# Layer 0 attention: the top-k mask for the even head of each pair is added to the Toeplitz bias on VectorE instead of entering PSUM by an identity matmul

A Trainium2 kernel in raw Bass, reviewed for correctness before it was run.

## The reference

~~~python
import math
import jax, jax.numpy as jnp
from jax import lax
import numpy as np
D_MODEL = 1024
BATCH = 1
SEQ = 512
DEPTH = 2
CHUNK = 64
N_MIXERS = 3
Q_BLOCK = 128
EPS = 1e-6
ROPE_THETA = 10000.0
NEG = -1e30
H_A = 16
DH_A = 64
H_IDX = 8
D_IDX = 64
D_IDX_ROPE = 32
TOPK_MAX = 256
T5_BUCKETS = 32
T5_MAX_DIST = 128
A_IN = 3 * H_A * DH_A + H_IDX * D_IDX + D_IDX + H_IDX
H_B = 16
Q_LORA = 256
KV_LORA = 128
QK_NOPE = 64
QK_ROPE = 32
V_DIM = 64
B_DOWN = Q_LORA + KV_LORA + QK_ROPE
H_C = 16
DH_C = 64
LEFT_CHUNKS = 8
REL_MAX_PAST = 128
REL_SPAN = REL_MAX_PAST + CHUNK
D_FF = 2816
CONV_W = 3
N_A = (DEPTH + 2) // N_MIXERS
N_B = (DEPTH + 1) // N_MIXERS
N_C = DEPTH // N_MIXERS
kernel_name = 'hybrid_chunk_causal_dsa_mla_band_convffn'
def rms_norm(x, g):
    xf = x.astype(jnp.float32)
    y = xf * lax.rsqrt(jnp.mean(xf * xf, axis=-1, keepdims=True) + EPS)
    return (y * g.astype(jnp.float32)).astype(x.dtype)
def rope_tables(seq, dim, dtype):
    inv = 1.0 / (ROPE_THETA ** (jnp.arange(0, dim, 2, dtype=jnp.float32) / dim))
    ang = jnp.arange(seq, dtype=jnp.float32)[:, None] * inv[None, :]
    return jnp.cos(ang).astype(dtype), jnp.sin(ang).astype(dtype)
def rope_tail(x, n_rot, cos, sin):
    xp, xr = x[..., :-n_rot], x[..., -n_rot:]
    x1, x2 = jnp.split(xr, 2, axis=-1)
    rot = jnp.concatenate([x1 * cos - x2 * sin, x1 * sin + x2 * cos], axis=-1)
    return jnp.concatenate([xp, rot], axis=-1)
def t5_bucket(rel):
    nb = T5_BUCKETS // 2
    max_exact = nb // 2
    n = jnp.abs(rel)
    large = max_exact + (jnp.log(jnp.maximum(n, 1).astype(jnp.float32) / max_exact)
                         / math.log(T5_MAX_DIST / max_exact) * (nb - max_exact)).astype(jnp.int32)
    large = jnp.minimum(large, nb - 1)
    return jnp.where(rel > 0, nb, 0) + jnp.where(n < max_exact, n, large)
def chunk_limit(pos):
    return (pos // CHUNK + 1) * CHUNK
def mixer_a(h, w_in, q_g, k_g, kidx_g, w_out, t5_bias):
    B, S, _ = h.shape
    topk = min(TOPK_MAX, S // 4)
    hd = H_A * DH_A
    q, k, v, qi, ki, wi = jnp.split(
        h @ w_in, [hd, 2 * hd, 3 * hd, 3 * hd + H_IDX * D_IDX, 3 * hd + H_IDX * D_IDX + D_IDX], axis=-1)
    q = rms_norm(q.reshape(B, S, H_A, DH_A), q_g)
    k = rms_norm(k.reshape(B, S, H_A, DH_A), k_g)
    v = v.reshape(B, S, H_A, DH_A)
    cos, sin = rope_tables(S, D_IDX_ROPE, h.dtype)
    qi = rope_tail(qi.reshape(B, S, H_IDX, D_IDX), D_IDX_ROPE, cos[:, None, :], sin[:, None, :])
    ki = rope_tail(rms_norm(ki, kidx_g), D_IDX_ROPE, cos, sin)
    pos = jnp.arange(S, dtype=jnp.int32)
    gather = jax.vmap(lambda arr, ib: arr[ib])
    def block(i):
        t0 = i * Q_BLOCK
        qb = lax.dynamic_slice_in_dim(q, t0, Q_BLOCK, axis=1)
        qib = lax.dynamic_slice_in_dim(qi, t0, Q_BLOCK, axis=1)
        wib = lax.dynamic_slice_in_dim(wi, t0, Q_BLOCK, axis=1)
        tq = t0 + jnp.arange(Q_BLOCK, dtype=jnp.int32)
        lim = chunk_limit(tq)
        sc = jnp.einsum('bqhd,bsd->bqhs', qib, ki).astype(jnp.float32) * (D_IDX ** -0.5)
        score = jnp.einsum('bqhs,bqh->bqs', jax.nn.relu(sc), wib.astype(jnp.float32)) * (H_IDX ** -0.5)
        score = jnp.where((pos[None, :] < lim[:, None])[None], score, -jnp.inf)
        _, idx = lax.top_k(score, topk)
        valid = idx < lim[None, :, None]
        ks = gather(k, idx)
        vs = gather(v, idx)
        logits = jnp.einsum('bqhd,bqkhd->bhqk', qb, ks).astype(jnp.float32) * (DH_A ** -0.5)
        bias = t5_bias[t5_bucket(idx - tq[None, :, None])]
        logits = logits + jnp.transpose(bias, (0, 3, 1, 2)).astype(jnp.float32)
        logits = jnp.where(valid[:, None], logits, NEG)
        p = jax.nn.softmax(logits, axis=-1).astype(vs.dtype)
        return jnp.einsum('bhqk,bqkhd->bqhd', p, vs)
    out = lax.map(block, jnp.arange(S // Q_BLOCK))
    out = jnp.transpose(out, (1, 0, 2, 3, 4)).reshape(B, S, hd)
    return out @ w_out
def mixer_b(h, w_down, qa_g, kva_g, w_uq, w_ukv, q_g, k_g, w_out):
    B, S, _ = h.shape
    cq, ckv, kr = jnp.split(h @ w_down, [Q_LORA, Q_LORA + KV_LORA], axis=-1)
    q = (rms_norm(cq, qa_g) @ w_uq).reshape(B, S, H_B, QK_NOPE + QK_ROPE)
    kv = (rms_norm(ckv, kva_g) @ w_ukv).reshape(B, S, H_B, QK_NOPE + V_DIM)
    k_nope, v = kv[..., :QK_NOPE], kv[..., QK_NOPE:]
    k = jnp.concatenate([k_nope, jnp.broadcast_to(kr[:, :, None, :], (B, S, H_B, QK_ROPE))], axis=-1)
    cos, sin = rope_tables(S, QK_ROPE, h.dtype)
    q = rope_tail(rms_norm(q, q_g), QK_ROPE, cos[:, None, :], sin[:, None, :])
    k = rope_tail(rms_norm(k, k_g), QK_ROPE, cos[:, None, :], sin[:, None, :])
    pos = jnp.arange(S, dtype=jnp.int32)
    scale = (QK_NOPE + QK_ROPE) ** -0.5
    def block(i):
        t0 = i * Q_BLOCK
        qb = lax.dynamic_slice_in_dim(q, t0, Q_BLOCK, axis=1)
        lim = chunk_limit(t0 + jnp.arange(Q_BLOCK, dtype=jnp.int32))
        logits = jnp.einsum('bqhd,bshd->bhqs', qb, k).astype(jnp.float32) * scale
        logits = jnp.where((pos[None, :] < lim[:, None])[None, None], logits, NEG)
        p = jax.nn.softmax(logits, axis=-1).astype(v.dtype)
        return jnp.einsum('bhqs,bshd->bqhd', p, v)
    out = lax.map(block, jnp.arange(S // Q_BLOCK))
    out = jnp.transpose(out, (1, 0, 2, 3, 4)).reshape(B, S, H_B * V_DIM)
    return out @ w_out
def mixer_c(h, w_in, q_g, k_g, rel_bias, w_out):
    B, S, _ = h.shape
    q, k, v = jnp.split(h @ w_in, 3, axis=-1)
    q = rms_norm(q.reshape(B, S, H_C, DH_C), q_g)
    k = rms_norm(k.reshape(B, S, H_C, DH_C), k_g)
    v = v.reshape(B, S, H_C, DH_C)
    pad = LEFT_CHUNKS * CHUNK
    band = pad + CHUNK
    kp = jnp.pad(k, ((0, 0), (pad, 0), (0, 0), (0, 0)))
    vp = jnp.pad(v, ((0, 0), (pad, 0), (0, 0), (0, 0)))
    qi = jnp.arange(CHUNK, dtype=jnp.int32)
    kj = jnp.arange(band, dtype=jnp.int32)
    dist = qi[:, None] - kj[None, :] + pad
    bias = rel_bias[:, jnp.clip(dist, -(CHUNK - 1), REL_MAX_PAST) + CHUNK - 1].astype(jnp.float32)
    scale = DH_C ** -0.5
    def chunk(c):
        t0 = c * CHUNK
        qc = lax.dynamic_slice_in_dim(q, t0, CHUNK, axis=1)
        kc = lax.dynamic_slice_in_dim(kp, t0, band, axis=1)
        vc = lax.dynamic_slice_in_dim(vp, t0, band, axis=1)
        key_ok = (t0 - pad + kj) >= 0
        logits = jnp.einsum('bqhd,bkhd->bhqk', qc, kc).astype(jnp.float32) * scale + bias
        logits = jnp.where(key_ok[None, None, None, :], logits, NEG)
        p = jax.nn.softmax(logits, axis=-1).astype(vc.dtype)
        return jnp.einsum('bhqk,bkhd->bqhd', p, vc)
    out = lax.map(chunk, jnp.arange(S // CHUNK))
    out = jnp.transpose(out, (1, 0, 2, 3, 4)).reshape(B, S, H_C * DH_C)
    return out @ w_out
def conv_ffn(h, w_up, conv_w, conv_b, w_down):
    S = h.shape[1]
    u = h @ w_up
    up = jnp.pad(u, ((0, 0), (CONV_W - 1, 0), (0, 0)))
    u = conv_b + sum(conv_w[j] * up[:, j:j + S] for j in range(CONV_W))
    gate, val = jnp.split(u, 2, axis=-1)
    return (jax.nn.silu(gate) * val) @ w_down
def setup_inputs(seed: int = 0) -> dict:
    key = jax.random.key(seed)
    ks = iter(jax.random.split(key, 32))
    f32 = jnp.float32
    def dense(shape, fan_in):
        return jax.random.normal(next(ks), shape, f32) * fan_in ** -0.5
    def gain(shape):
        return 1.0 + 0.05 * jax.random.normal(next(ks), shape, f32)
    def small(shape, s):
        return s * jax.random.normal(next(ks), shape, f32)
    return {
        'x': jax.random.normal(next(ks), (BATCH, SEQ, D_MODEL), f32),
        'norm_mix': gain((DEPTH, D_MODEL)),
        'norm_ffn': gain((DEPTH, D_MODEL)),
        't5_bias': small((T5_BUCKETS, H_A), 0.5),
        'a_w_in': dense((N_A, D_MODEL, A_IN), D_MODEL),
        'a_q_norm': gain((N_A, DH_A)),
        'a_k_norm': gain((N_A, DH_A)),
        'a_kidx_norm': gain((N_A, D_IDX)),
        'a_w_out': dense((N_A, H_A * DH_A, D_MODEL), H_A * DH_A),
        'b_w_down': dense((N_B, D_MODEL, B_DOWN), D_MODEL),
        'b_q_a_norm': gain((N_B, Q_LORA)),
        'b_kv_a_norm': gain((N_B, KV_LORA)),
        'b_w_uq': dense((N_B, Q_LORA, H_B * (QK_NOPE + QK_ROPE)), Q_LORA),
        'b_w_ukv': dense((N_B, KV_LORA, H_B * (QK_NOPE + V_DIM)), KV_LORA),
        'b_q_norm': gain((N_B, QK_NOPE + QK_ROPE)),
        'b_k_norm': gain((N_B, QK_NOPE + QK_ROPE)),
        'b_w_out': dense((N_B, H_B * V_DIM, D_MODEL), H_B * V_DIM),
        'c_w_in': dense((N_C, D_MODEL, 3 * H_C * DH_C), D_MODEL),
        'c_q_norm': gain((N_C, DH_C)),
        'c_k_norm': gain((N_C, DH_C)),
        'c_rel_bias': small((N_C, H_C, REL_SPAN), 0.5),
        'c_w_out': dense((N_C, H_C * DH_C, D_MODEL), H_C * DH_C),
        'f_w_up': dense((DEPTH, D_MODEL, 2 * D_FF), D_MODEL),
        'f_conv_w': dense((DEPTH, CONV_W, 2 * D_FF), CONV_W),
        'f_conv_b': small((DEPTH, 2 * D_FF), 0.01),
        'f_w_down': dense((DEPTH, D_FF, D_MODEL), D_FF),
    }
def reference(x, norm_mix, norm_ffn, t5_bias,
              a_w_in, a_q_norm, a_k_norm, a_kidx_norm, a_w_out,
              b_w_down, b_q_a_norm, b_kv_a_norm, b_w_uq, b_w_ukv, b_q_norm, b_k_norm, b_w_out,
              c_w_in, c_q_norm, c_k_norm, c_rel_bias, c_w_out,
              f_w_up, f_conv_w, f_conv_b, f_w_down):
    for layer in range(DEPTH):
        h = rms_norm(x, norm_mix[layer])
        kind = layer % N_MIXERS
        j = layer // N_MIXERS
        if kind == 0:
            m = mixer_a(h, a_w_in[j], a_q_norm[j], a_k_norm[j], a_kidx_norm[j], a_w_out[j], t5_bias)
        elif kind == 1:
            m = mixer_b(h, b_w_down[j], b_q_a_norm[j], b_kv_a_norm[j], b_w_uq[j], b_w_ukv[j],
                        b_q_norm[j], b_k_norm[j], b_w_out[j])
        else:
            m = mixer_c(h, c_w_in[j], c_q_norm[j], c_k_norm[j], c_rel_bias[j], c_w_out[j])
        x = x + m
        x = x + conv_ffn(rms_norm(x, norm_ffn[layer]), f_w_up[layer], f_conv_w[layer],
                         f_conv_b[layer], f_w_down[layer])
    return x
_drawn_inputs = setup_inputs
def setup_inputs(seed=0):
    import zlib
    import numpy as np
    out = dict(_drawn_inputs(seed))
    spreads = {}
    factors = {'a_q_norm': 5.39,
     'a_k_norm': 5.29,
     'b_q_a_norm': 8.0,
     'b_kv_a_norm': 5.328,
     'b_q_norm': 8.0,
     'b_k_norm': 8.0,
     'f_conv_b': 5.37}
    for name, (base, spread) in spreads.items():
        noise = np.random.default_rng([zlib.crc32(name.encode()), seed]).standard_normal(out[name].shape)
        drawn = base * np.exp(spread * noise) if base else spread * noise
        out[name] = __import__('jax').numpy.asarray(drawn.astype(out[name].dtype))
    for name, factor in factors.items():
        out[name] = (out[name] * factor).astype(out[name].dtype)
    return out
~~~

## The kernel before

This version passed the check below.

Parts that the change does not touch are left out, as marked.

~~~python
from contextlib import ExitStack
import numpy as np
import concourse.bass as bass
from concourse import mybir
F32 = mybir.dt.float32
F32R = mybir.dt.float32r
BF16 = mybir.dt.bfloat16
ALU = mybir.AluOpType
ACT = mybir.ActivationFunctionType
AX = mybir.AxisListType.X
P = 128
S = 512
D = 1024
KD = D // P
T = S // P
CHUNK = 64
EPS = 1e-6
NEG = -1e30
SCORE_OUT = -3.0e38
SCORE_TAKEN = -3.3e38
SCORE_CUT = -3.2e38
BIG = 3.0e38
H = 16
DH = 64
PAIRS = H // 2
H_IDX = 8
D_IDX = 64
ROT = 32
HALF = ROT // 2
TOPK = min(256, S // 4)
A_QI = 3 * D
A_KI = A_QI + H_IDX * D_IDX
A_SMALL = D_IDX + H_IDX
A_IN = A_KI + A_SMALL
Q_LORA = 256
KV_LORA = 128
B_DOWN = Q_LORA + KV_LORA + ROT
DB = DH + ROT
QW = H * DB
FF = 2816
FT = FF // P
CT = 2 * FT
UP_STEPS = FT // 2
SLOT = 2048
BLOCK_N = [128 * (b + 1) for b in range(T)]
ROW = sum(BLOCK_N)
UNITS = 3 * PAIRS
U_PARTS = (((1, 0, 256), (0, 256, 128)), ((2, 0, 384),), ((3, 0, 512),))
U_COLS = (384, 384, 512)
U_MASK = (0, 384, 768)
MASK_AT = {1: 0, 0: 256, 2: 384, 3: 768}
MIX_AT = (((1, 0), (1, 1), (0, 0)), ((2, 0), (2, 1), (2, 2)), ((3, 0), (3, 1), (3, 2), (3, 3)))
V_KIDX = 36 + 4 * 2 * CT
V_LAT = V_KIDX + D_IDX + 2 * ROT
V_COLS = V_LAT + Q_LORA + KV_LORA
C_COLS = P + 2 * T * HALF
SUMS_BANK = (4, 0, 4, 0)
AHEAD = 5
G_MIX, G_FFN = 0, 16
G_AQ, G_AK, G_BQ, G_BK = 32, 33, 34, 35
G_COLS = 36
U_A = 0
U_AOUT = U_A + 16
U_UP = [U_AOUT + KD, 0]
U_DOWN = [U_UP[0] + 2 * UP_STEPS, 0]
U_B = U_DOWN[0] + FT
U_BOUT = U_B + 6
U_UP[1] = U_BOUT + KD
U_DOWN[1] = U_UP[1] + 2 * UP_STEPS
U_END = U_DOWN[1] + FT
A_CHUNKS = [(A_KI, A_SMALL, "ki"), (A_QI, 512, "qi"), (0, 512, "q"), (512, 512, "q"),
            (D, 512, "k"), (D + 512, 512, "k"), (2 * D, 512, "v"), (2 * D + 512, 512, "v")]
ROUNDS = TOPK // 8
POOL_LO = (U_A + 6, U_A + 16)
TOPK_BEFORE = {3: 4, 4: 8, 5: 8, 6: 9}
TOPK_AMONG = {3: 4, 4: 5, 5: 5, 6: 5}
QI_FROM = 1
assert sum(TOPK_BEFORE.values()) + sum(TOPK_AMONG.values()) == 3 * ROUNDS
ORDER = {0: tuple(range(KD)), 1: (4, 5, 6, 7, 0, 1, 2, 3), 2: (2, 3, 0, 1, 4, 5, 6, 7),
# ... lines 80 to 84 left out
def unit_words(u):
# ... lines 86 to 97 left out
    return SLOT if u < U_DOWN[1] else D
def score_bank(u, e):
    return 2 * (u % 2) + e
def turn_bank(u, e):
# ... lines 102 to 114 left out
def hybrid_layers_kernel(nc, xt, vectors, t5_bias, a_in_wide, a_in_small, a_w_out, b_w_down, b_w_uq,
                         b_w_ukv, b_w_out, f_up, f_w_down, constants, bucket_of, out):
    bias_rows = nc.dram_tensor("bias_rows", [H, 640], F32, kind="Internal").ap()
    bias_tiles = nc.dram_tensor("bias_tiles", [H, P, S], F32, kind="Internal").ap()
    with ExitStack() as ctx:
        def sb(name, shape, dt=F32, scope=ctx):
            return scope.enter_context(nc.sbuf_tensor(name, shape, dt))
        def sem(name):
            return ctx.enter_context(nc.semaphore(name))
# ... lines 124 to 127 left out
        with ExitStack() as scope:
# ... lines 129 to 133 left out
            cq_lo = sb("cq_lo", [P, 2, S], F32R, scope)
        act = sb("act", [P, 24, S])
        vec = sb("vec", [P, V_COLS])
        con = sb("con", [P, C_COLS])
# ... lines 138 to 181 left out
        probsT = [sb(f"probsT{j}", [P, 2, S]) for j in range(2)]
        toep = [[rope_tmp[:].rearrange("p a n -> p (a n)"), toep_a1], [toep_b0, toep_b1]]
        with ExitStack() as scope:
            qT = sb("qT", [P, 16, S], F32, scope)
# ... lines 186 to 189 left out
        rbc = sb("rbc", [P, S])
        diag = sb("diag", [P, T, P])
        sb("pad_q", [P, 16 * S - (4 * S + 4 * (S + 4) + 4 * S + 2 * S)])
        ps = ctx.enter_context(nc.psum_tensor("ps", [P, 8, 512], F32))
        qi_tok = [act[:, 0:4], act[:, 4:8]]
        qiT, kiT = act[:, 16:20], act[:, 20]
        ki_tok = qT[:, 8:9, :].rearrange("p a (t n) -> p (a t) n", t=T)
        score = act[:, 21:24].rearrange("p a n -> p (a n)")
        a_tmp = qT[:, 9:16].rearrange("p a n -> p (a n)")
        work = a_tmp[:, 0:1152]
        mask = sb("mask", [P, ROW], BF16)
        ident16 = sb("ident16", [P, P], BF16)
        corner = sb("corner", [P, S])
        relu = [a_tmp[:, 1152 + 512 * j:1664 + 512 * j] for j in range(3)]
        a_sq = a_tmp[:, 2688:3200]
        ki_sq = a_tmp[:, 3200:3264]
        ki_feat = a_sq[0:A_SMALL, :]
        ki_raw = act[:, 21, 0:T * A_SMALL].rearrange("p (t n) -> p t n", t=T)
        qi_tmp = a_tmp[:, 3264:3520].rearrange("p (j n) -> p j n", j=2)
        bucket = v[0:32, 0, 0:640]
        t5 = v[0:32, 1, 0:H]
        bias_sb = act[0:H, 22:24].rearrange("p a n -> p (a n)")[:, 0:640]
        lat = act[:, 0:4, 0:B_DOWN]
        b_scr = act[:, 4, 0:Q_LORA]
        SC_AT = {1: 0, 2: 256, 3: 640}
        w_raw = [sem("w_raw0"), sem("w_raw1")]
        w_first, w_first_hi, w_first_lo = sem("w_first"), sem("w_first_hi"), sem("w_first_lo")
        w_hi_upper, w_lo_upper = sem("w_hi_upper"), sem("w_lo_upper")
        w_hi_done = sem("w_hi_done")
        w_lo_done = sem("w_lo_done")
        x_in = [sem(f"x_in{j}") for j in range(4)]
        v_in = sem("v_in")
        b_in = sem("b_in")
        c_in = sem("c_in")
        zeroed = sem("zeroed")
        rows_mm = sem("rows_mm")
        rows_sb = sem("rows_sb")
        bias_out = sem("bias_out")
        act_seq, dve_seq, pool_seq = sem("act_seq"), sem("dve_seq"), sem("pool_seq")
        out_sem = sem("out_sem")
        x_new = {n: sem(f"x_new{n}") for n in range(1, 5)}
        hi_ok = [sem(f"hi_ok{n}") for n in range(4)]
        lo_ok = [sem(f"lo_ok{n}") for n in range(4)]
# ... lines 233 to 246 left out
        ki_mm = sem("ki_mm")
        ki_out = sem("ki_out")
        ki_root = sem("ki_root")
        v_free = sem("v_free")
        ki_rot = sem("ki_rot")
        tp_done = sem("tp_done")
        tp_out = sem("tp_out")
        ix_mm = sem("ix_mm")
        ix_relu = sem("ix_relu")
        ix_acc = sem("ix_acc")
        keep_ok = sem("keep_ok")
        s_ok = [sem(f"s_ok{n}") for n in range(2)]
        l_ok = [sem(f"l_ok{n}") for n in range(2)]
        e_ok = [sem(f"e_ok{n}") for n in range(2)]
        r_ok = [sem(f"r_ok{n}") for n in range(2)]
        p_ok = [sem(f"p_ok{n}") for n in range(2)]
        t_ok = [sem(f"t_ok{n}") for n in range(2)]
        pt_act = [sem(f"pt_act{n}") for n in range(2)]
        pt_dve = [sem(f"pt_dve{n}") for n in range(2)]
        o_ok = [sem(f"o_ok{n}") for n in range(2)]
        o_out = [sem(f"o_out{n}") for n in range(2)]
        toep_in = [[sem(f"toep_in{p}{e}") for e in range(2)] for p in range(2)]
        r_hi = [sem(f"r_hi{n}") for n in range(4)]
        r_lo = [sem(f"r_lo{n}") for n in range(4)]
        r_used = [sem(f"r_used{n}") for n in range(4)]
        r_done = [sem(f"r_done{n}") for n in range(4)]
        f_done = [sem(f"f_done{n}") for n in range(2)]
        f_in = [sem(f"f_in{n}") for n in range(2)]
        f_t2 = [sem(f"f_t2{n}") for n in range(2)]
        f_t1 = [sem(f"f_t1{n}") for n in range(2)]
        f_t0 = [sem(f"f_t0{n}") for n in range(2)]
        f_silu = [sem(f"f_silu{n}") for n in range(2)]
        f_act = [sem(f"f_act{n}") for n in range(2)]
        pb_half, pb_done = sem("pb_half"), sem("pb_done")
        pb_raw = sem("pb_raw")
        pb_root = sem("pb_root")
        pb_lat = sem("pb_lat")
        pb_krot = sem("pb_krot")
        pb_cT, pb_chi, pb_clo = sem("pb_cT"), sem("pb_chi"), sem("pb_clo")
        m_mm = sem("m_mm")
        m_sq = sem("m_sq")
        m_red = sem("m_red")
        m_root = sem("m_root")
# ... lines 290 to 303 left out
        def _(sp):
            def load(u, src, dst=None, k=None):
                s = u % 2 if k is None else k
                if not isinstance(u, int) or u >= 2:
                    sp.wait_ge(w_lo_done, u - 1)
                sp.dma_start(dst if dst is not None else raw[:, s, :], src).then_inc(w_raw[s], 16)
# ... lines 310 to 335 left out
            def load_toep(i, e):
                sp.dma_start(toep[i % 2][e][:, :], bias_tiles[2 * i + e]).then_inc(toep_in[i % 2][e], 16)
            sp.wait_ge(bias_out, 32)
            sp.wait_ge(pa_half, len(A_CHUNKS))
# ... lines 340 to 373 left out
        def _(pool):
            chain = Chain(pool, pool_seq)
            pool.memset(ones[:], 1.0).then_inc(zeroed, 1)
            pool.memset(eps[:], EPS).then_inc(zeroed, 1)
            chain.then_wait(pool.memset(corner[:], 0.0))
            pool.memset(corner[0:CHUNK, S - CHUNK:S], NEG).then_inc(corner_ok, 1)
            pool.wait_ge(v_in, 16)
            pool.wait_ge(c_in, 16 * 2)
            def rotate(lead, x1, x2, c, s, done):
# ... lines 383 to 389 left out
                chain.then_wait(pool.tensor_tensor(x1, x1, t1, ALU.subtract))
                ins = pool.tensor_tensor(x2, x2, t2, ALU.add)
                if done is None:
                    chain.then_wait(ins)
# ... lines 394 to 398 left out
            for k in range(1, KD):
                pool.wait_ge(sq_ok, k + 1)
                if k > 1:
                    pool.wait_ge(sq_sum, k - 1)
                pool.tensor_tensor(sq[:, 0, :], sq[:, 0, :], sq[:, k, :], ALU.add).then_inc(sq_sum, 1)
            for t in range(T):
                pool.wait_ge(pa_free, t + 1)
# ... lines 406 to 408 left out
            def normed(n, u):
                slot = u % 4
                for e in range(2):
                    if e == 0:
                        pool.wait_ge(r_ok[n], u + 1)
                    for p, (b, at, w) in enumerate(U_PARTS[u % 3]):
                        x = probs[slot][:, e, at:at + w]
                        ins = pool.tensor_scalar(x, x, inv_sum[:, slot, e, p:p + 1], 1.0, ALU.mult, ALU.mult)
                    ins.then_inc(p_ok[n], 1)
            for u in range(POOL_LO[0], POOL_LO[1]):
# ... lines 419 to 421 left out
                pool.tensor_tensor(w_lo[:, s, :], raw[:, s, :], w_hi[:, s, :].bitcast(F32), ALU.subtract)\
                    .then_inc(w_lo_done, 1)
            for u in range(UNITS):
                normed(0, u)
            for t in range(T):
# ... lines 427 to 448 left out
        def _(sc):
# ... lines 450 to 590 left out
            def pair_out(n, i):
                sc.wait_ge(o_ok[n], i + 1)
                sc.activation(act[:, i, :], ps[:, 7, :], ACT.Copy).then_inc(o_out[n], 1)
            def act_hi(n, kk, b, first):
                if not first:
                    sc.wait_ge(r_used[n], kk - 1)
                sc.activation(a_hi[:, b, :], act[:, kk, :], ACT.Copy).then_inc(r_hi[n], 1)
            def attention(n):
                for s in range(UNITS):
# ... lines 600 to 636 left out
            def feed_forward(l):
                n = 2 * l + 1
                def tap2(i, q, first):
# ... lines 640 to 643 left out
                    sc.activation(cv[:, q, :], u_in[:, q, 2:2 + S], ACT.Identity,
                                  bias=conv[:, 3, bass.ds(ch, 1)], scale=conv[:, 2, bass.ds(ch, 1)])\
                        .then_inc(f_t2[l], 1)
                def step(i, first=False, last=False):
                    if first:
                        hi(U_UP[l] + 2, (f_done[l], 2))
# ... lines 650 to 668 left out
                    else:
                        hi(U_UP[l] + 2 * i + 3, (f_done[l], 4 * i + 4), SLOT, 1)
                step(0, first=True)
                with sc.Fori(1, UP_STEPS - 1) as i:
                    step(i)
                step(UP_STEPS - 1, last=True)
            attention(0)
            onto_residual(0, U_AOUT, KD, 1, G_FFN, U_UP[0])
            feed_forward(0)
            onto_residual(1, U_DOWN[0], FT, 2, G_MIX + KD, U_B)
            def latent_roots(t):
                sc.wait_ge(pb_raw, t + 1)
                for j, (at, w) in enumerate(((0, Q_LORA), (Q_LORA, KV_LORA), (Q_LORA + KV_LORA, ROT))):
                    total = kr_ss[:, t:t + 1] if j == 2 else small[:, t, j:j + 1]
                    chain.then_wait(sc.activation(b_scr[:, 0:w], lat[:, t, at:at + w], ACT.Square,
                                                  accum_out=total))
                sc.activation(small[:, t, 2:3], small[:, t, 0:1], ACT.Sqrt, bias=eps[:, 0:1],
# ... lines 686 to 700 left out
            def turned_heads(g, c):
# ... lines 702 to 709 left out
                else:
                    sc.activation(act[0:DB, 8 + 4 * c:12 + 4 * c, t * P:(t + 1) * P], bank, ACT.Copy)\
                        .then_inc(k_ev_act, 1)
            def heads_from_bank(g, c):
# ... lines 714 to 763 left out
        def _(dve):
# ... lines 765 to 781 left out
            def total_squares(n):
                dve.wait_ge(sq_ok, KD * (n + 1))
                for m in (4, 2):
                    chain.then_wait(dve.tensor_tensor(sq[:, 0:m, :], sq[:, 0:m, :], sq[:, m:2 * m, :], ALU.add))
                dve.tensor_tensor(sq[:, 0, :], sq[:, 0, :], sq[:, 1, :], ALU.add).then_inc(sq_total, 1)
            def token_rstd(n):
                dve.wait_ge(std_ok, n + 1)
# ... lines 789 to 810 left out
            def rotate_queries(t):
                qv = qi_tok[0][:, t, :].rearrange("p (h d) -> p h d", d=D_IDX)
                x1, x2 = qv[:, :, 32:48], qv[:, :, 48:64]
                c = cos[:, t, :].unsqueeze(1).to_broadcast([P, H_IDX, HALF])
                s = sin[:, t, :].unsqueeze(1).to_broadcast([P, H_IDX, HALF])
                t1, t2 = (qi_tmp[:, j, :].rearrange("p (h f) -> p h f", f=HALF) for j in range(2))
                dve.tensor_tensor(t1, x2, s, ALU.mult)
                chain.then_wait(dve.tensor_tensor(t2, x1, s, ALU.mult))
                dve.tensor_tensor(x1, x1, c, ALU.mult)
                chain.then_wait(dve.tensor_tensor(x2, x2, c, ALU.mult))
                dve.tensor_tensor(x1, x1, t1, ALU.subtract).then_inc(qi_rot, 1)
                dve.tensor_tensor(x2, x2, t2, ALU.add).then_inc(qi_rot, 1)
                dve.wait_ge(qi_rot, 2 * (t + 1 - QI_FROM))
            def topk_round(r):
                b, q = 1 + r // ROUNDS, r % ROUNDS
                at, n = SC_AT[b], BLOCK_N[b]
                left = score[:, at:at + n] if q == 0 else work[:, at:at + n]
                chain.then_wait(dve.max(best8[:], left))
                chain.then_wait(dve.match_replace(work[:, at:at + n], best8[:], left, SCORE_TAKEN))
                if q == ROUNDS - 1:
                    dve.tensor_scalar(mask[:, MASK_AT[b]:MASK_AT[b] + n], work[:, at:at + n],
                                      SCORE_CUT, NEG, ALU.is_gt, ALU.mult).then_inc(keep_ok, 1)
            def logits(n, u):
                i, slot = u // 3, u % 4
                for e in range(2):
                    if n == 0 and u % 3 == 0:
                        dve.wait_ge(toep_in[i % 2][e], 16 * (i // 2 + 1))
                    add = toep[i % 2][e] if n == 0 else corner
                    dve.wait_ge(s_ok[n], 2 * u + e + 1)
                    for p, (b, at, w) in enumerate(U_PARTS[u % 3]):
                        dve.nop(nofuse=True)
                        ins = dve.tensor_tensor_reduce(probs[slot][:, e, at:at + w],
                                                       ps[:, score_bank(u, e), at:at + w], add[:, S - w:S],
                                                       -1.0, BIG, ALU.add, ALU.min,
                                                       neg_max[:, slot, e, p:p + 1])
                    ins.then_inc(l_ok[n], 1)
            def inverse_sums(n, u):
                slot, parts = u % 4, len(U_PARTS[u % 3])
                dve.wait_ge(e_ok[n], 2 * u + 2)
                dve.reciprocal(inv_sum[:, slot, :, 0:parts], sums[:, slot, :, 0:parts]).then_inc(r_ok[n], 1)
            sqn = 0
            ixn = 0
            topk_done = 0
            for c, (c0, n, kind) in list(enumerate(A_CHUNKS))[1:]:
                for r in range(TOPK_BEFORE.get(c, 0)):
                    topk_round(topk_done + r)
                topk_done += TOPK_BEFORE.get(c, 0)
                lo(U_A + 2 * c + 2)
                if c == 1:
                    token_rstd(0)
                    dve.tensor_copy(ident16[:], ident)
                    chain.then_wait(dve.memset(mask[:, MASK_AT[0]:MASK_AT[0] + P], 0.0))
                    dve.memset(mask[0:CHUNK, MASK_AT[0] + CHUNK:MASK_AT[0] + P], NEG).then_inc(keep_ok, 1)
                    for t in range(T):
                        dve.wait_ge(ki_root, t + 1)
# ... lines 866 to 872 left out
                for t in token_tiles(kind):
                    if kind == "qi":
                        dve.wait_ge(qi_raw, t + 1 - QI_FROM)
                        rotate_queries(t)
                    elif kind in "qk":
                        sqn += 1
                        dve.wait_ge(pa_sq, sqn)
                        dve.tensor_reduce(hs[:, 0, 0:8], a_sq.rearrange("p (h d) -> p h d", d=DH), AX, ALU.add)\
                            .then_inc(pa_ss, 1)
                        dve.wait_ge(pa_root, sqn)
                        head_factors()
                        if c == 2 and t >= QI_FROM:
                            dve.wait_ge(tp_done, t + 1 - QI_FROM)
                        elif c >= 4:
                            dve.wait_ge(tp_done, T + 1 - QI_FROM + T * (c - 4) + t + 1)
                        dve.scalar_tensor_tensor(qi_tok[c % 2][:, t, :].rearrange("p (h d) -> p h d", d=DH),
                                                 ps[:, t, :].rearrange("p (h d) -> p h d", d=DH),
                                                 rstd[:, t:t + 1],
                                                 hf[:, 0, 0:8].unsqueeze(2).to_broadcast([P, 8, DH]),
                                                 ALU.mult, ALU.mult).then_inc(pa_free, 1)
                    among = TOPK_AMONG.get(c, 0)
                    for r in range(among * t // T, among * (t + 1) // T):
                        topk_round(topk_done + r)
                topk_done += TOPK_AMONG.get(c, 0)
                if c == len(A_CHUNKS) - 1:
                    logits(0, 0)
                    logits(0, 1)
                    inverse_sums(0, 0)
                    logits(0, 2)
                else:
                    lo(U_A + 2 * c + 3)
                if c == 2:
                    dve.wait_ge(pa_free, T)
                    for b in range(1, T):
                        at, w = SC_AT[b], BLOCK_N[b]
                        for h in range(H_IDX):
                            dve.wait_ge(ix_relu, ixn + 1)
                            if h == 0:
                                dve.wait_ge(bias_out, 16)
                                dve.tensor_scalar(score[:, at:at + w], relu[ixn % 3][:, 0:w], wi[:, b, 0:1],
                                                  None, ALU.mult).then_inc(ix_acc, 1)
                            else:
                                dve.wait_ge(ix_acc, ixn)
                                dve.scalar_tensor_tensor(score[:, at:at + w], relu[ixn % 3][:, 0:w],
                                                         wi[:, b, h:h + 1], score[:, at:at + w],
                                                         ALU.mult, ALU.add).then_inc(ix_acc, 1)
                            ixn += 1
                        dve.wait_ge(ix_acc, ixn)
                        chain.then_wait(dve.memset(score[0:CHUNK, at + w - CHUNK:at + w], SCORE_OUT))
            def turned_probs(n, u, e):
                dve.wait_ge(t_ok[n], 2 * u + e + 1)
                w = U_COLS[u % 3]
                dve.tensor_copy(probsT[u % 2][:, e, 0:w], ps[:, turn_bank(u, e), 0:w]).then_inc(pt_dve[n], 1)
            def act_lo(n, kk, b):
                dve.wait_ge(r_hi[n], kk + 1)
                dve.tensor_tensor(a_lo[:, b, :], act[:, kk, :], a_hi[:, b, :].bitcast(F32), ALU.subtract)\
                    .then_inc(r_lo[n], 1)
            def attention(n):
                for s in range(UNITS):
                    if s + 1 < UNITS:
                        inverse_sums(n, s + 1)
                    if s == UNITS - 3:
                        act_lo(2 * n, 0, 0)
                    for e in range(2):
                        if not out_by_scalar(s, e):
                            turned_probs(n, s, e)
                    if s + 3 < UNITS:
                        logits(n, s + 3)
                    if n == 1 and s == UNITS - 4:
                        lo(U_BOUT)
                    if s == UNITS - 2:
                        lo((U_AOUT, U_BOUT)[n] + 1)
                        act_lo(2 * n, 1, 1)
            def onto_residual(n, u0, tiles, n_next, gain_at, nxt):
                with dve.Fori(0, tiles // 2 - 1) as i:
                    for b in range(2):
                        lo(u0 + 2 * i + b + 2, D, b)
                        act_lo(n, 2 * i + b + 2, b)
                order = ORDER[n_next]
                if n_next < 4:
                    half = unit_words(nxt) // 2
                    dve.wait_ge(w_hi_upper, n + 1)
                    dve.tensor_tensor(w_lo[:, 0, D:D + half], raw[:, 0, D:D + half],
                                      w_hi[:, 0, D:D + half].bitcast(F32), ALU.subtract).then_inc(w_lo_upper, 1)
                for j, k in enumerate(order):
                    dve.wait_ge(r_done[n], j + 1)
                    dve.tensor_tensor(xT[:, k, :], xT[:, k, :], ps[:, k, :], ALU.add).then_inc(x_new[n_next], 1)
                    if n_next < 4 and 0 < j < KD - 1:
                        prepare_lo(n_next, order[j - 1], gain_at)
                if n_next < 4:
# ... lines 963 to 970 left out
            def feed_forward(l):
# ... lines 972 to 983 left out
                def taps(i, qs):
                    for q in qs:
                        ch = l * CT + (q // 2) * FT + 2 * i + q % 2
                        dve.wait_ge(f_t2[l], 4 * i + q + 1)
                        dve.scalar_tensor_tensor(cv[:, q, :], u_in[:, q, 1:1 + S], conv[:, 1, bass.ds(ch, 1)],
                                                 cv[:, q, :], ALU.mult, ALU.add).then_inc(f_t1[l], 1)
                    for q in qs:
                        ch = l * CT + (q // 2) * FT + 2 * i + q % 2
                        dve.wait_ge(f_t1[l], 4 * i + q + 1)
                        dve.scalar_tensor_tensor(cv[:, q, :], u_in[:, q, 0:S], conv[:, 0, bass.ds(ch, 1)],
                                                 cv[:, q, :], ALU.mult, ALU.add).then_inc(f_t0[l], 1)
                def ffn_step(i, first=False, last=False):
                    scaled(i, 0, first)
                    scaled(i, 1, first)
                    if first:
                        pass
                    elif last:
                        lo(U_DOWN[l])
                        act_lo(n, 0, 0)
# ... lines 1003 to 1012 left out
                    for q in range(2):
                        dve.wait_ge(f_silu[l], 2 * i + q + 1)
                        dve.tensor_tensor(act[:, 2 * i + q, :], cv[:, q, :], cv[:, 2 + q, :], ALU.mult)\
                            .then_inc(f_act[l], 1)
                    if not last:
                        lo(U_UP[l] + 2 * i + 3, SLOT, 1)
                ffn_step(0, first=True)
                with dve.Fori(1, UP_STEPS - 1) as i:
                    ffn_step(i)
                ffn_step(UP_STEPS - 1, last=True)
            attention(0)
            onto_residual(0, U_AOUT, KD, 1, G_FFN, U_UP[0])
# ... lines 1025 to 1055 left out
            def head_sums(g, c):
# ... lines 1057 to 1064 left out
                dve.tensor_reduce(hs[:, g % 2, 4 * c:4 * c + 4],
                                  b_sq[:, c, 0:4 * w].rearrange("p (h d) -> p h d", d=w), AX, ALU.add)\
                    .then_inc(m_red, 1)
            def normed_heads(g):
# ... lines 1069 to 1080 left out
            for g in range(11):
# ... lines 1082 to 1085 left out
                if g >= 7:
                    t = g - 7
                    for c in (2, 3):
                        dve.wait_ge(m_tp, 16 + 4 * t + c + 1)
                        dve.tensor_copy(act[0:DB, 8 + 4 * c:12 + 4 * c, t * P:(t + 1) * P],
                                        ps[0:DB, 4 + c, :].rearrange("p (h n) -> p h n", n=P))\
                            .then_inc(k_ev_dve, 1)
                if g == 7:
                    normed_heads(6)
                if g < 8:
                    for c in range(4):
                        head_sums(g, c)
                    if g >= 4:
                        dve.wait_ge(m_red, 4 * (g + 1))
                        dve.tensor_scalar(hs[:, g % 2, :], hs[:, g % 2, :], kr_ss[:, g - 4:g - 3], None, ALU.add)\
                            .then_inc(kss_ok, 1)
                if g == 0:
# ... lines 1103 to 1118 left out
        def _(pe):
            def token_sums(n):
# ... lines 1121 to 1127 left out
                for t in range(T):
                    ins = pe.matmul(ps[:, bank, t:t + 1], sq[:, 0, t * P:(t + 1) * P], ones[:, 0:1],
                                    start=True, stop=True)
                ins.then_inc(ss_ok, 1)
            pe.wait_ge(b_in, 16 * 2)
            pe.matmul(ps[0:H, 5, :], t5, bucket[:, 0:512], start=True, stop=True)
            pe.matmul(ps[0:H, 6, 0:128], t5, bucket[:, 512:640], start=True, stop=True).then_inc(rows_mm, 1)
            for k in range(KD):
                if k % 4 == 0:
                    pe.wait_ge(w_lo_done, k // 4 + 1)
                pe.wait_ge(lo_ok[0], k + 1)
                cols = slice((k % 4) * A_SMALL, (k % 4 + 1) * A_SMALL)
                ins = product3(pe, ps[0:A_SMALL, 7, :], w_hi[:, k // 4, cols], w_lo[:, k // 4, cols],
                               h_hi[:, k, :], h_lo[:, k, :], k == 0, k == KD - 1)
                if k == 3:
                    ins.then_inc(pa_half, 1)
            ins.then_inc(ki_mm, 1)
            def scores(n, u):
                i, j = u // 3, u % 3
                if u >= 2:
                    pe.wait_ge(l_ok[n], 2 * (u - 2) + 2)
                if n == 0:
                    if i == 0:
                        pe.wait_ge(keep_ok, 2 + j)
                    for e in range(2):
                        pe.matmul(ps[:, score_bank(u, e), 0:U_COLS[j]], ident16[:],
                                  mask[:, U_MASK[j]:U_MASK[j] + U_COLS[j]], start=True, stop=False)
                    for b, at, w in U_PARTS[j]:
                        for e in range(2):
                            part, rows = slice(e * DH, (e + 1) * DH), slice(b * P, (b + 1) * P)
                            ins = pe.matmul(ps[:, score_bank(u, e), at:at + w], qT[part, i, rows],
                                            act[part, 8 + i, 0:w], start=False,
                                            stop=at + w == U_COLS[j])
                            if at + w == U_COLS[j]:
                                ins.then_inc(s_ok[n], 1)
                else:
                    if j == 0 and i == 2:
                        pe.wait_ge(k_ev_act, 2 * T)
                    if j == 0 and i == 4:
                        pe.wait_ge(k_ev_dve, 2 * T)
                    for e in range(2):
                        for b, at, w in U_PARTS[j]:
                            ins = pe.matmul(ps[:, score_bank(u, e), at:at + w],
                                            qT[0:DB, 2 * i + e, b * P:(b + 1) * P],
                                            act[0:DB, 8 + 2 * i + e, 0:w], start=True, stop=True)
                        ins.then_inc(s_ok[n], 1)
            def rows(c, s, t, tiles):
                for kk in tiles:
                    k = 4 * s + kk
                    cols, tok = slice(kk * 512, (kk + 1) * 512), slice(t * P, (t + 1) * P)
                    ins = product3(pe, ps[:, t if c < 7 else 4 + t, :], h_hi[:, k, tok], h_lo[:, k, tok],
                                   w_hi[:, s, cols], w_lo[:, s, cols], k == 0, k == KD - 1)
                return ins
            def index_pair(p):
# ... lines 1182 to 1184 left out
                for n in (2 * p, 2 * p + 1):
                    h = n % H_IDX
                    r = D_IDX * (h % 2)
                    pe.matmul(ps[:, 4 + n % 4, 0:BLOCK_N[b]], qiT[r:r + D_IDX, h // 2, b * P:(b + 1) * P],
                              kiT[r:r + D_IDX, 0:BLOCK_N[b]], start=True, stop=True).then_inc(ix_mm, 1)
            for c, (c0, n, kind) in list(enumerate(A_CHUNKS))[1:]:
                for s in range(2):
# ... lines 1192 to 1204 left out
                    for t in range(T):
                        if s == 0 and c == 2 and t >= QI_FROM:
                            pe.wait_ge(qi_raw, t + 1 - QI_FROM)
                        elif s == 0 and 3 <= c <= 6:
                            pe.wait_ge(pa_free, 4 * (c - 2) + t + 1)
                        elif s == 0 and c == 7:
                            pe.wait_ge(tp_out, 4 * T + 1 - QI_FROM + t + 1)
                        if c == 3 and s == 0:
                            for kk in range(4):
# ... lines 1214 to 1216 left out
                                ins = rows(c, s, t, (kk,))
                        elif t in token_tiles(kind):
                            ins = rows(c, s, t, (2, 3) if split else range(4))
                        if s == 1 and t not in token_tiles(kind):
                            continue
                        if s == 1:
                            ins.then_inc(pa_done, 1)
                        elif t == T - 1:
                            ins.then_inc(pa_half, 1)
                        if c == 1 and s == 0 and t == 0:
# ... lines 1227 to 1242 left out
                        if c == 2 and s == 0:
# ... lines 1244 to 1248 left out
                            src = qi_tok[0]
                        elif 3 <= c <= 6 and s == 1:
                            pe.wait_ge(pa_free, 4 * (c - 2) + t + 1)
                            pe.wait_ge(tp_out, T + 1 - QI_FROM + max(0, T * (c - 4) + t + 1))
# ... lines 1253 to 1261 left out
            def turn(n, u):
                slot = u % 4
                for e in range(2):
# ... lines 1265 to 1269 left out
                    pe.wait_ge(p_ok[n], 2 * u + e + 1)
                    for c in range(U_COLS[u % 3] // P):
                        ins = pe.transpose(ps[:, turn_bank(u, e), c * P:(c + 1) * P],
                                           probs[slot][:, e, c * P:(c + 1) * P], ident)
# ... lines 1274 to 1297 left out
            def early_rows(n, b):
                if b == 0:
                    pe.wait_ge(l_ok[n // 2], 2 * UNITS)
                pe.wait_ge(w_lo_done, (U_AOUT, U_BOUT)[n // 2] + b + 1)
                pe.wait_ge(r_lo[n], b + 1)
                for d in range(4):
                    tile_product(d, b, b == 0, False)
            def attention(n):
                for s in range(UNITS):
                    turn(n, s)
                    if s + 3 < UNITS:
                        scores(n, s + 3)
                    if s:
                        mix(n, s - 1)
                    if s == UNITS - 2:
                        early_rows(2 * n, 0)
                    if s == UNITS - 1:
                        early_rows(2 * n, 1)
                mix(n, UNITS - 1)
            def onto_residual(n, u0, tiles):
                def rows(i, first=False):
                    for b in range(2):
                        pe.wait_ge(w_lo_done, u0 + 2 * i + b + 1)
                        pe.wait_ge(r_lo[n], 2 * i + b + 1)
                        for d in range(KD) if n % 2 or not first else (4, 5, 6, 7):
                            if first and b == 0 and n % 2 == 0 and d == 4:
                                pe.wait_ge(pt_act[n // 2], PAIRS)
# ... lines 1325 to 1340 left out
                for j, d in enumerate(ORDER[n + 1]):
                    if j >= AHEAD:
                        tile_product(d, 0, False, False)
                    tile_product(d, 1, False, True).then_inc(r_done[n], 1)
            def feed_forward(l):
                n = 2 * l + 1
# ... lines 1347 to 1502 left out
def kernel(**inputs):
# ... lines 1504 to 1515 left out
    arrays = {
        "xt": a["x"][0].T.reshape(KD, P, S).transpose(1, 0, 2),
        "vectors": np.concatenate([columns(
            a["norm_mix"], a["norm_ffn"], np.tile(a["a_q_norm"][0], 2), np.tile(a["a_k_norm"][0], 2),
# ... lines 1520 to 1533 left out
    for name in arrays:
        arrays[name] = np.ascontiguousarray(arrays[name])
        aps[name] = nc.dram_tensor(f"in_{name}", arrays[name].shape, F32, kind="ExternalInput").ap()
    aps["out"] = nc.dram_tensor("out_y", (P, KD, S), F32, kind="ExternalOutput").ap()
# ... lines 1538 to 1542 left out
~~~

## The change

The change takes one identity-times-mask matmul per unit off TensorE in the first layer's attention. VectorE forms bias plus mask for the even head ahead of time, in a spare region of `act` with one section per unit kind, and `logits` adds that sum to the raw scores in its existing `tensor_tensor_reduce`. The odd head keeps the old route. The sums are prepared one unit ahead of use, and a new semaphore `masked` orders them with `logits`.

~~~diff
--- before.py
+++ after.py
@@ -207,8 +207,9 @@
         ki_raw = act[:, 21, 0:T * A_SMALL].rearrange("p (t n) -> p t n", t=T)
         qi_tmp = a_tmp[:, 3264:3520].rearrange("p (j n) -> p j n", j=2)
         bucket = v[0:32, 0, 0:640]
         t5 = v[0:32, 1, 0:H]
+        bias_mask = act[:, 16:19].rearrange("p a n -> p (a n)")
         bias_sb = act[0:H, 22:24].rearrange("p a n -> p (a n)")[:, 0:640]
         lat = act[:, 0:4, 0:B_DOWN]
         b_scr = act[:, 4, 0:Q_LORA]
         SC_AT = {1: 0, 2: 256, 3: 640}
@@ -264,8 +265,9 @@
         pt_act = [sem(f"pt_act{n}") for n in range(2)]
         pt_dve = [sem(f"pt_dve{n}") for n in range(2)]
         o_ok = [sem(f"o_ok{n}") for n in range(2)]
         o_out = [sem(f"o_out{n}") for n in range(2)]
+        masked = sem("masked")
         toep_in = [[sem(f"toep_in{p}{e}") for e in range(2)] for p in range(2)]
         r_hi = [sem(f"r_hi{n}") for n in range(4)]
         r_lo = [sem(f"r_lo{n}") for n in range(4)]
         r_used = [sem(f"r_used{n}") for n in range(4)]
@@ -829,19 +831,34 @@
                 chain.then_wait(dve.match_replace(work[:, at:at + n], best8[:], left, SCORE_TAKEN))
                 if q == ROUNDS - 1:
                     dve.tensor_scalar(mask[:, MASK_AT[b]:MASK_AT[b] + n], work[:, at:at + n],
                                       SCORE_CUT, NEG, ALU.is_gt, ALU.mult).then_inc(keep_ok, 1)
+            def mask_bias(u):
+                i, at0 = u // 3, U_MASK[u % 3]
+                if u % 3 == 0:
+                    dve.wait_ge(toep_in[i % 2][0], 16 * (i // 2 + 1))
+                for b, at, w in U_PARTS[u % 3]:
+                    ins = dve.tensor_tensor(bias_mask[:, at0 + at:at0 + at + w], toep[i % 2][0][:, S - w:S],
+                                            mask[:, at0 + at:at0 + at + w], ALU.add)
+                ins.then_inc(masked, 1)
             def logits(n, u):
                 i, slot = u // 3, u % 4
                 for e in range(2):
-                    if n == 0 and u % 3 == 0:
-                        dve.wait_ge(toep_in[i % 2][e], 16 * (i // 2 + 1))
-                    add = toep[i % 2][e] if n == 0 else corner
+                    if n == 0 and e == 0:
+                        dve.wait_ge(masked, u + 1)
+                    elif n == 0 and u % 3 == 0:
+                        dve.wait_ge(toep_in[i % 2][1], 16 * (i // 2 + 1))
                     dve.wait_ge(s_ok[n], 2 * u + e + 1)
                     for p, (b, at, w) in enumerate(U_PARTS[u % 3]):
+                        if n:
+                            add = corner[:, S - w:S]
+                        elif e:
+                            add = toep[i % 2][1][:, S - w:S]
+                        else:
+                            add = bias_mask[:, U_MASK[u % 3] + at:U_MASK[u % 3] + at + w]
                         dve.nop(nofuse=True)
                         ins = dve.tensor_tensor_reduce(probs[slot][:, e, at:at + w],
-                                                       ps[:, score_bank(u, e), at:at + w], add[:, S - w:S],
+                                                       ps[:, score_bank(u, e), at:at + w], add,
                                                        -1.0, BIG, ALU.add, ALU.min,
                                                        neg_max[:, slot, e, p:p + 1])
                     ins.then_inc(l_ok[n], 1)
             def inverse_sums(n, u):
@@ -894,12 +911,15 @@
                     for r in range(among * t // T, among * (t + 1) // T):
                         topk_round(topk_done + r)
                 topk_done += TOPK_AMONG.get(c, 0)
                 if c == len(A_CHUNKS) - 1:
+                    for u in range(3):
+                        mask_bias(u)
                     logits(0, 0)
                     logits(0, 1)
                     inverse_sums(0, 0)
                     logits(0, 2)
+                    mask_bias(3)
                 else:
                     lo(U_A + 2 * c + 3)
                 if c == 2:
                     dve.wait_ge(pa_free, T)
@@ -937,8 +957,10 @@
                         if not out_by_scalar(s, e):
                             turned_probs(n, s, e)
                     if s + 3 < UNITS:
                         logits(n, s + 3)
+                    if n == 0 and s + 4 < UNITS:
+                        mask_bias(s + 4)
                     if n == 1 and s == UNITS - 4:
                         lo(U_BOUT)
                     if s == UNITS - 2:
                         lo((U_AOUT, U_BOUT)[n] + 1)
@@ -1148,17 +1170,16 @@
                     pe.wait_ge(l_ok[n], 2 * (u - 2) + 2)
                 if n == 0:
                     if i == 0:
                         pe.wait_ge(keep_ok, 2 + j)
-                    for e in range(2):
-                        pe.matmul(ps[:, score_bank(u, e), 0:U_COLS[j]], ident16[:],
-                                  mask[:, U_MASK[j]:U_MASK[j] + U_COLS[j]], start=True, stop=False)
+                    pe.matmul(ps[:, score_bank(u, 1), 0:U_COLS[j]], ident16[:],
+                              mask[:, U_MASK[j]:U_MASK[j] + U_COLS[j]], start=True, stop=False)
                     for b, at, w in U_PARTS[j]:
                         for e in range(2):
                             part, rows = slice(e * DH, (e + 1) * DH), slice(b * P, (b + 1) * P)
                             ins = pe.matmul(ps[:, score_bank(u, e), at:at + w], qT[part, i, rows],
-                                            act[part, 8 + i, 0:w], start=False,
-                                            stop=at + w == U_COLS[j])
+                                            act[part, 8 + i, 0:w], start=e == 0,
+                                            stop=e == 0 or at + w == U_COLS[j])
                             if at + w == U_COLS[j]:
                                 ins.then_inc(s_ok[n], 1)
                 else:
                     if j == 0 and i == 2:
~~~

## The check

The check is the build for the chip, then a run in the instruction-level simulator with its race detector on. The run must end, and the outputs must be finite and agree with the reference within bounds. The ways it can end:

A. it passes
B. a data race: two accesses to the same memory (SBUF, PSUM or DRAM) that nothing orders, a PSUM bank conflict among them
C. a semaphore race: a wait that different increments can meet, or an increment or clear that is not ordered with a wait and can change what the wait sees
D. deadlock or hang: instructions wait on each other for ever, whether the build finds the cycle, the simulator stops, or the run times out
E. NaN or inf turns up in an output or on the way
F. wrong values: finite, but they differ from the reference by more than the check allows
G. a read of memory that was never written or still holds another tile's data, or an access out of bounds
H. the build refuses the kernel: no space, an operand or instruction that the hardware rules do not allow, or a check of the builder such as low-precision accumulation
I. the chip stops the program with an error

## The review, before the run

**`bias_mask` space and aliasing.** It is `act[:, 16:19]`, 1536 columns. The last section ends at 768 + 512 = 1280, so it fits. The region was `qiT`. Its last TensorE readers are the index matmuls. VectorE waited on `ix_relu` for all 24 of them, and ScalarE could only produce those after the matmuls, so the first overwrite is ordered. Keys sit in `act[:, 8:16]` and outputs in `act[:, 0:8]`, so neither overlaps.

**`bias_mask` reuse.** At step s, `mask_bias(s + 4)` overwrites the section that `logits(0, s + 1)` read. In the same step `inverse_sums(n, s + 1)` has already waited `e_ok >= 2(s+1)+2`, which needs those logits finished. `mask_bias(3)` follows `inverse_sums(0, 0)`, which covers `logits(0, 0)`. Safe.

**`masked` counts.** Units 0 to 2, then 3, then 4 to 23 from s = 0 to 19, give 24 increments, all from VectorE in order. `logits(0, u)` waits `u + 1`, and `mask_bias(u)` is always issued earlier. No deadlock and no ambiguous increment.

**Toeplitz tiles.** `mask_bias(3i)` waits `toep_in[i % 2][0]` for the right count, and `logits` waits for the odd tile. The even tile is now read earlier than before, and `l_ok` of the unit still follows that read. The wait for pair i comes after `logits(3i - 1)`. A reload released by the logits of pair i-2 cannot be blocked by it. The reload lines are not shown.

**PSUM.** For e = 0 each part is one matmul with `start=True, stop=True` on disjoint columns. By the Trainium skill's PSUM page, a start clears the written bits of the bank but not its data, so the first part's values survive the second's start. Layer 1 already does this. For e = 1 the mask matmul still starts the bank. `s_ok` still rises twice per unit, e = 0 first.

**Numerics and layout.** Unmasked entries get bias + 0. Masked ones absorb the small terms into -1e30 as before. `at0 + at` matches `MASK_AT` for blocks 1, 0, 2 and 3. The bf16 second operand should be legal.

**`mask`, the least trusted place.** VectorE was only its writer; it is now also a reader. The writer ends a block with `SCORE_CUT, NEG, ALU.is_gt, ALU.mult).then_inc(keep_ok, 1)`. The only `keep_ok` wait shown is `pe.wait_ge(keep_ok, 2 + j)` on TensorE. `mask_bias` does not wait for it.

Blocks 0, 1 and 2 are covered by accident. Later top-k rounds run `chain.then_wait(...)`, and such a wait retires everything VectorE issued before it.

Block 3 has no such cover. 29 + 19 = 48 rounds, so round 47 is the last and falls at t = 3 of chunk 6. After it VectorE issues `lo(15)` (a Pool unit), `lo(16)`, nothing for the v tiles of chunk 7, then `mask_bias(0)`, `(1)`, `(2)`. The last reads `mask[:, 768:1280]`, which round 47 wrote.

The waits on that path lead elsewhere. `lo` should wait for ScalarE's high half. `toep_in[0][0]` follows the SP engine's `pa_half` wait, which TensorE meets in chunk 7 before any need of `keep_ok`. `masked` is first waited in `logits(0, 0)`, after all three calls. An SP wait for `lo(16)` ahead of the Toeplitz loads would close the gap. However, the next weight loads probably come after those tiles, since unit 19 must wait for `lo(17)` at s = 22.

Program order alone is not taken as enough elsewhere in this kernel. `f_t1`, `ix_acc`, `qi_rot` and the chain all guard VectorE against itself, and the new `masked` wait does the same. The VectorE skill page says the pipeline drain is no visibility fence for a same-engine read after write, though one intervening op cured the measured cases. On silicon the four instructions between would probably hide it. A detector that needs a semaphore edge would report it.

Chances: A 0.29, B 0.59, C 0.02, D 0.04, E 0.01, F 0.02, G 0.01, H 0.02, I 0.00.

Forecast: B

## The result

The version failed with a data race.

~~~text
RaceCondition: Single-core race (core 0)
READ(mask) without proper synchronization with prior op WRITE(mask) which is DVE instruction #230, but this READ is only synchronized with DVE instructions through #229.
Prior Instruction I-2644 : DVE TensorScalarPtr wait:S[dve_seq]>=133 out=[dt.bfloat16@mask_set+768:[[1280, 128], [1, 512]]] in=[dt.float32@qT_set+5248:[[8192, 128], [1, 512]], -320000000000000000000000000000000000000, -1000000000000000000000000000000] op0=AluOpType.is_gt reverse0=False op1=AluOpType.mult reverse1=False apply_transpose=False is_tensor_scalar_addr=False is_scalar_tensor_tensor=False is_tensor_tensor_scan=False negate_second_output=False  update:S[keep_ok]++1
Current Instruction I-2652 : DVE TensorTensor out=[dt.float32@act_set+8960:[[12288, 128], [1, 512]]] in=[dt.float32@rope_tmp_set:[[512, 128], [1, 512]], dt.bfloat16@mask_set+768:[[1280, 128], [1, 512]]] op=AluOpType.add  update:S[masked]++1
~~~

## The repair

A later version passed the same check. Against the failing version:

~~~diff
--- before.py
+++ after.py
@@ -828,18 +828,20 @@
                 at, n = SC_AT[b], BLOCK_N[b]
                 left = score[:, at:at + n] if q == 0 else work[:, at:at + n]
                 chain.then_wait(dve.max(best8[:], left))
                 chain.then_wait(dve.match_replace(work[:, at:at + n], best8[:], left, SCORE_TAKEN))
                 if q == ROUNDS - 1:
                     dve.tensor_scalar(mask[:, MASK_AT[b]:MASK_AT[b] + n], work[:, at:at + n],
                                       SCORE_CUT, NEG, ALU.is_gt, ALU.mult).then_inc(keep_ok, 1)
             def mask_bias(u):
                 i, at0 = u // 3, U_MASK[u % 3]
+                if i == 0:
+                    dve.wait_ge(keep_ok, 2 + u)
                 if u % 3 == 0:
                     dve.wait_ge(toep_in[i % 2][0], 16 * (i // 2 + 1))
                 for b, at, w in U_PARTS[u % 3]:
                     ins = dve.tensor_tensor(bias_mask[:, at0 + at:at0 + at + w], toep[i % 2][0][:, S - w:S],
                                             mask[:, at0 + at:at0 + at + w], ALU.add)
                 ins.then_inc(masked, 1)
             def logits(n, u):
                 i, slot = u // 3, u % 4
                 for e in range(2):
~~~

## Why

The change made VectorE a reader of `mask`, which until then it had only written. `mask_bias(u)` reads `mask[:, at0 + at:at0 + at + w]`, and no VectorE wait before that read covers the write of the last block.

**The write.** `topk_round` finishes a block with `dve.tensor_scalar(mask[:, MASK_AT[b]:MASK_AT[b] + n], ...)` and `.then_inc(keep_ok, 1)`. `TOPK_BEFORE` and `TOPK_AMONG` add up to 29 + 19 = 48 rounds. Before the rounds spread through chunk 6, 4 + 4 + 8 + 5 + 8 + 5 + 9 = 43 are done. The last five are 43 to 47, and `range(5 * 3 // 4, 5)` puts 46 and 47 at t = 3. Round 47 has b = 1 + 47 // 16 = 3 and q = 15, so it writes `mask[:, 768:1280]`. The message shows this as I-2644: output `mask_set+768` with 512 columns, and `update:S[keep_ok]++1`.

**The read.** In the last chunk `mask_bias(0)`, `mask_bias(1)` and `mask_bias(2)` run before `logits(0, 0)`. Unit 2 is block 3, with `U_MASK[2]` = 768. I-2652 writes `act_set+8960`; `act[:, 16]` starts at 16 × 512 = 8192, and 8960 − 8192 = 768. It reads `mask_set+768` with 512 columns and updates `masked`, so it is `mask_bias(2)`.

**Why nothing orders them.** Round 47's writer itself waits `dve_seq` >= 133 for the chained instructions before it. That fits the tool's statement that the reader is synchronized through #229 while the write is #230. Between the write and the read, no wait on VectorE's path depends on that write's completion. The `toep_in[0][0]` wait in `mask_bias(0)` evidently carries no such edge. The one printed wait on `keep_ok` is TensorE's `pe.wait_ge(keep_ok, 2 + j)`, which orders TensorE's reads and what waits on them; `mask_bias(2)` waits on neither. Program order on VectorE does not satisfy the detector.

Blocks 0, 1 and 2 escape because later rounds call `chain.then_wait(...)`, which covers the earlier writes on the same engine. The report agrees: it names the block 3 read, although `mask_bias(0)` and `mask_bias(1)` come earlier in code order.

**The repair.** It adds `if i == 0:` with `dve.wait_ge(keep_ok, 2 + u)`. `keep_ok` rises four times, all from VectorE: once for the block 0 memset and once each for blocks 1, 2 and 3. For u = 2 the wait is for 4, the full total, which only round 47's completion can supply. This is a true completion edge, so it cures the fault and does not merely silence the detector. It cannot deadlock, because all four increments are issued earlier on the same engine.

For units 0 and 1 the wait asks for 2 and 3. By the argument above these orders already held, so a wait at u = 2 alone would probably have been enough; that is not run. Later pairs need no wait, since every later `mask_bias` follows the one that waited.

The other lines of the change passed the check unaltered in the repaired version: the `start=e == 0` flags, the `masked` counts, and the use of `act[:, 16:19]`.

## On a chip

Harm is possible in principle but unlikely as the code stands. The Trainium skill's VectorE page says the pipeline drain does not make a same-engine read after write safe, but that one intervening VectorE op removed the stale reads it measured. Here `mask_bias(0)` and `mask_bias(1)` put at least three such ops between write and read; no chip run is shown.

## The review in hindsight

The review was right in both the letter and the place. The deciding step was to see that `mask` had gained a reader on its own writing engine: "VectorE was only its writer; it is now also a reader." It then looked for a wait on `keep_ok` and found it only on TensorE.

Counting the 48 rounds to place round 47 at t = 3 of chunk 6 separated block 3 from the blocks that later chained rounds cover. The tool named exactly that write and that read.

It also tested the indirect path through `lo(16)` and `toep_in` and judged that it probably gave no edge, which the run confirmed. That path depends on lines left out, so its hedge there was fair. No real flaw shows.

## What to carry to other kernels

When a change moves an operand from one engine to another, list the semaphore waits that the old reader used and check that the new reader has them too, even if the new reader is the engine that wrote the data. Program order on VectorE is not a completion edge for the race detector. Where chained waits of later work happen to cover earlier writes, check the last write of the series on its own, because no later member of the series follows it to supply that cover.
